# A change to a kernel

A Trainium2 kernel in raw Bass. Each change is traced through the code before it is run; then its result is given, and at the end why.

## The inputs

From the reference program:

~~~python
D_MODEL = 1024
BATCH = 1
SEQ = 512
DEPTH = 2
GRID_W = 64
CTX_LEN = 256
N_MIXERS = 2
EPS = 1e-6
NEG_INF = -1e30
GLA_HEADS = 4
GLA_DK = D_MODEL // 2
GLA_DV = D_MODEL
GLA_HK = GLA_DK // GLA_HEADS
GLA_HV = GLA_DV // GLA_HEADS
GLA_GATE_RANK = 16
GLA_GATE_NORM = 16.0
GLA_CHUNK = 64
GLA_IN = 2 * GLA_DK + 2 * GLA_DV + 2 * GLA_GATE_RANK
SWA_HEADS = 16
SWA_KV_HEADS = 2
SWA_HD = 64
SWA_WINDOW = 128
SWA_BLOCK = 128
SWA_Q = SWA_HEADS * SWA_HD
SWA_KV = SWA_KV_HEADS * SWA_HD
SWA_QKV = SWA_Q + 2 * SWA_KV
ROPE_THETA = 10000.0
FFN_HIDDEN = ((8 * D_MODEL + 3 * 256 - 1) // (3 * 256)) * 256
kernel_name = "hybrid_gla_swa_sink_prefix_dit"
f32 = jnp.float32
_drawn_inputs = setup_inputs
def setup_inputs(seed: int = 0) -> dict:
    key = jax.random.key(seed)
    ks = jax.random.split(key, 20)
    n_gla = (DEPTH + 1) // 2
    n_swa = DEPTH // 2
    D = D_MODEL
    def nrm(k, shape, s):
        return jax.random.normal(k, shape, f32) * s
    return {
        "x": nrm(ks[0], (BATCH, SEQ, D), 1.0),
        "c": nrm(ks[1], (BATCH, D), 1.0),
        "ctx": nrm(ks[2], (BATCH, CTX_LEN, D), 1.0),
        "c_ctx": nrm(ks[3], (D,), 1.0),
        "w_ada": nrm(ks[4], (DEPTH, D, 6 * D), 0.5 * D ** -0.5),
        "b_ada": nrm(ks[5], (DEPTH, 6 * D), 0.01),
        "norm_mix": 1.0 + nrm(ks[6], (DEPTH, D), 0.02),
        "norm_ffn": 1.0 + nrm(ks[7], (DEPTH, D), 0.02),
        "gla_w_in": nrm(ks[8], (n_gla, D, GLA_IN), D ** -0.5),
        "gla_w_gate_up": nrm(ks[9], (n_gla, 2, GLA_GATE_RANK, GLA_DK), GLA_GATE_RANK ** -0.5),
        "gla_b_gate_up": nrm(ks[10], (n_gla, 2, GLA_DK), 0.1),
        "gla_w_o": nrm(ks[11], (n_gla, GLA_DV, D), GLA_DV ** -0.5),
        "gla_o_norm": 1.0 + nrm(ks[12], (n_gla, GLA_HV), 0.02),
        "swa_w_qkv": nrm(ks[13], (n_swa, D, SWA_QKV), D ** -0.5),
        "swa_b_qkv": nrm(ks[14], (n_swa, SWA_QKV), 0.01),
        "swa_w_o": nrm(ks[15], (n_swa, SWA_Q, D), SWA_Q ** -0.5),
        "swa_sinks": nrm(ks[16], (n_swa, SWA_HEADS), 0.5),
        "ffn_w_in": nrm(ks[17], (DEPTH, D, 2 * FFN_HIDDEN), D ** -0.5),
        "ffn_w_out": nrm(ks[18], (DEPTH, FFN_HIDDEN, D), FFN_HIDDEN ** -0.5),
        "norm_final": 1.0 + nrm(ks[19], (D,), 0.02),
    }
def setup_inputs(seed=0):
    import zlib
    import numpy as np
    out = dict(_drawn_inputs(seed))
    spreads = {}
    factors = {'b_ada': 3.748,
     'norm_mix': 6.835,
     'norm_ffn': 6.624,
     'gla_b_gate_up': 6.378,
     'gla_o_norm': 8.0,
     'swa_b_qkv': 37.402,
     'swa_sinks': 8.0,
     'norm_final': 8.071}
    for name, (base, spread) in spreads.items():
        noise = np.random.default_rng([zlib.crc32(name.encode()), seed]).standard_normal(out[name].shape)
        drawn = base * np.exp(spread * noise) if base else spread * noise
        out[name] = __import__('jax').numpy.asarray(drawn.astype(out[name].dtype))
    for name, factor in factors.items():
        out[name] = (out[name] * factor).astype(out[name].dtype)
    return out
~~~

## The kernel

This version passes the check below. Parts that the changes do not touch are left out, as marked.

~~~python
import concourse.bass as bass
import numpy as np
from concourse import mybir
from concourse.alu_op_type import AluOpType as ALU
F32 = mybir.dt.float32
F32R = mybir.dt.float32r
BF16 = mybir.dt.bfloat16
I32 = mybir.dt.int32
U8 = mybir.dt.uint8
ACT = mybir.ActivationFunctionType
AX = mybir.AxisListType
P = 128
D = 1024
DC = D // P
LX, LC = 512, 256
T = LC + LX
TILES = T // P
CTX, LAT = (0, LC), (LC, T)
# ... lines 19 to 22 left out
GH, GK, GV = 4, 128, 256
# ... lines 24 to 27 left out
SH, HD, WB = 16, 64, 128
NB = LX // WB
NEG = -1e30
QK0, V0, R0, GO0, F0 = 0, 4, 8, 12, 16
FFN_SLABS = FC + 4 * len(PARTS)
KV0 = F0 + FFN_SLABS
# ... lines 34 to 36 left out
N_SLABS = F1 + FFN_SLABS
N_UNITS = 2 * 6 * D // 256 - 8
V_BADA, V_NMIX, V_NFFN, V_NFIN, V_BG, V_ON, V_BQ, V_C, V_CC = 0, 96, 112, 128, 136, 144, 146, 156, 164
NVEC = 172
def trunk(nc, x, c, ctx_in, c_ctx, w_ada, b_ada, norm_mix, norm_ffn, gla_w_in, gla_w_gate_up, gla_b_gate_up,
# ... lines 42 to 46 left out
    def at(name, offset, shape, dt=F32):
        size = int(np.prod(shape[1:])) * {F32: 4, F32R: 4, I32: 4, BF16: 2, U8: 1}[dt]
        assert base + offset + size <= nc.sbuf_usable_end, name
        return nc.alloc_sbuf_tensor_at(name, shape, dt, offset=base + offset)
    ROW = T * 4
    xT = at("xT", 0, [P, DC, T])
    H = DC * ROW
# ... lines 54 to 58 left out
    y_fin = at("y_fin", H, [P, DC, LX])
# ... lines 60 to 66 left out
    A = ADA + SLAB
# ... lines 68 to 73 left out
    q_st = at("q_st", A, [P, SH, LX], F32R)
    k_st = at("k_st", A + SH * LX * 4, [P, 2, 2, T], F32R)
    v_tok = at("v_tok", A + SH * LX * 4 + 4 * ROW, [P, TILES, P])
    y_out = at("y_out", A, [P, 4, D])
    TM = A + 2 * DC * ROW
    tmp = [at(f"tmp{j}", TM + j * ROW, [P, T]) for j in range(4)]
    sq = [at(f"sq{j}", TM + (4 + j) * ROW, [P, T]) for j in range(2)]
    ssq = at("ssq", TM + 6 * ROW, [P, T])
    dgl = at("dgl", TM + 7 * ROW, [P, TILES, P])
# ... lines 83 to 92 left out
    kend2 = at("kend2", TM + 6 * ROW, [P, 2, T])
    r_act = at("r_act", TM + 8 * ROW, [P, 2, T])
    S = at("S", TM + 10 * ROW, [P, 2, 2, GV])
    A_f = at("A_f", TM + 10 * ROW + 4096, [P, 3, P])
    A_b = at("A_b", TM + 10 * ROW + 5632, [P, 3, P])
    g_low = at("g_low", TM + 10 * ROW + 7168, [48, T])
    g_up = at("g_up", TM + 10 * ROW + 10240, [48, GH * GK])
    g_w = at("g_w", TM, [P, DC, P])
    g_wlo = at("g_wlo", TM, [P, DC, P], F32R)
# ... lines 102 to 107 stand in the diff
    sinT = at("sinT", TM + 35456, [P, LX])
    vT = at("vT", TM + 37504, [P, T])
    dgp = at("dgp", TM + 40576, [P, 2, P])
    ident_b = at("ident_b", TM + 41600, [P, P], BF16)
    m_prev = at("m_prev", TM + 41856, [P, P], BF16)
    m_next = at("m_next", TM + 42112, [P, P], BF16)
    off = [TM + 43008]
# ... lines 115 to 118 left out
    ident = small("ident", [P, P])
# ... lines 120 to 123 left out
    vec = small("vec", [P, NVEC])
    mods = small("mods", [P, 96, 2])
    cT = small("cT", [P, DC, 2])
    cT4 = small("cT4", [P, DC, 4], F32R)
    u_row = small("u_row", [4, 256])
    sel = small("sel", [4, 2])
    amul = small("amul", [P, DC, 2])
    std = small("std", [P, TILES])
    rstd = small("rstd", [P, TILES])
# ... lines 133 to 139 left out
    ps = nc.alloc_psum_tensor("ps", [P, 8 * 512], F32)
    def bank(b, lo=0, n=512):
        return ps[:, b * 512 + lo:b * 512 + lo + n]
    S67 = bank(6, 256, T)
    def sem(name):
        return nc.alloc_semaphore(name)
    in_vec, in_x, in_ada, in_gw, in_cos = sem("in_vec"), sem("in_x"), [sem(f"in_ada{j}") for j in range(8)], sem("in_gw"), sem("in_cos")
    in_w = [sem("in_w0"), sem("in_w1")]
    in_unit, out_done = sem("in_unit"), sem("out_done")
    whi_ok, wlo_ok, slab_done = sem("whi_ok"), sem("wlo_ok"), sem("slab_done")
    out_free = [sem("out_free0"), sem("out_free1")]
    ada_done, row_ok, turned, mod_ok = sem("ada_done"), sem("row_ok"), sem("turned"), sem("mod_ok")
    pre_done, pre_ok, uhi_ok, ulo_ok, c4h_ok, c4_ok, band_ok = (sem(s) for s in (
        "pre_done", "pre_ok", "uhi_ok", "ulo_ok", "c4h_ok", "c4_ok", "band_ok"))
    const_ok, resets_ok, vtp_done, vec_ok, c_ok, xt_done = sem("const_ok"), sem("resets_ok"), sem("vtp_done"), sem("vec_ok"), sem("c_ok"), sem("xt_done")
    x_ok, sq_ok, sum_ok, ssq_ok = sem("x_ok"), sem("sq_ok"), sem("sum_ok"), sem("ssq_ok")
    ss_done, std_ok, rs_ok, dg_ok, bc_done = sem("ss_done"), sem("std_ok"), sem("rs_ok"), sem("dg_ok"), sem("bc_done")
    amul_ok, t_ok, hh_ok, h_ok = sem("amul_ok"), sem("t_ok"), sem("hh_ok"), sem("h_ok")
    sg_ok, ah_ok, a_ok = sem("sg_ok"), sem("ah_ok"), sem("a_ok")
    gw_ok, gwh_ok, gwl_ok, gl_done, gl_ok = sem("gw_ok"), sem("gwh_ok"), sem("gwl_ok"), sem("gl_done"), sem("gl_ok")
    z_done, za_ok, ze_ok, zl_ok, zm_ok, ls_ok, cs_ok = (sem(s) for s in ("z_done", "za_ok", "ze_ok", "zl_ok", "zm_ok", "ls_ok", "cs_ok"))
    e1_ok, e2_ok, e3_ok, d3_ok, qd_ok, ke_ok, ki_ok = (sem(s) for s in ("e1_ok", "e2_ok", "e3_ok", "d3_ok", "qd_ok", "ke_ok", "ki_ok"))
    kt_done, kk_ok, a_done, am_ok, as_ok = (sem(s) for s in ("kt_done", "kk_ok", "a_done", "am_ok", "as_ok"))
    kv_done, s_ok, inter_done, core_done = (sem(s) for s in ("kv_done", "s_ok", "inter_done", "core_done"))
    osq_ok, f1_ok, f2_ok, goh_ok, go_ok = (sem(s) for s in ("osq_ok", "f1_ok", "f2_ok", "goh_ok", "go_ok"))
    y_ok, sw_ok, yc_ok, yr_ok, qh_ok, ql_ok, vb_ok, vt_done, vt_ok = (sem(s) for s in (
        "y_ok", "sw_ok", "yc_ok", "yr_ok", "qh_ok", "ql_ok", "vb_ok", "vt_done", "vt_ok"))
# ... lines 167 to 180 stand in the diff
        return ap.rearrange("p (m o) -> p m o", o=1).to_broadcast([ap.shape[0], ap.shape[1], n])
    def seg(b0, chunk, s):
        if chunk == 0:
            return ps[:, b0 * 512 + 256 + s[0]:b0 * 512 + 256 + s[1]]
        return bank(b0, 0, LC) if s == CTX else bank(b0 + 2)
# ... lines 186 to 192 left out
    def _(sp):
        def load_slab(n, i, pieces, kc=8):
            if n >= 2:
                sp.wait_ge(slab_done, n - 1 + 2 * i)
            for dst, src in pieces(n % 2):
                sp.dma_start(dst, src).then_inc(in_w[n % 2], 16)
# ... lines 199 to 211 left out
        def load_unit(a, i=0):
            if a == 0:
                sp.wait_ge(pre_done, 8)
            else:
                sp.wait_ge(ada_done, a + i)
# ... lines 217 to 219 left out
        with nc.allow_non_contiguous_dma(reason="small vectors"):
            sp.dma_start(vec_a[:, :], b_ada.rearrange("l (e p) -> (l e) p", p=P)).then_inc(in_vec, 16)
            r = 0
            for src in (norm_mix.rearrange("l (e p) -> (l e) p", p=P), norm_ffn.rearrange("l (e p) -> (l e) p", p=P),
# ... lines 224 to 228 left out
                sp.dma_start(vec_b[r:r + m, :], src).then_inc(in_vec, 16)
                r += m
            sp.dma_start(sinks[:, :], swa_sinks).then_inc(in_vec, 16)
        sp.dma_start(x_in[:, 0:2, :], ctx_in[0].rearrange("(a p) d -> p a d", p=P)).then_inc(in_x, 16)
        sp.dma_start(x_in[:, 2:TILES, :], x[0].rearrange("(a p) d -> p a d", p=P)).then_inc(in_x, 16)
# ... lines 234 to 236 left out
        for n in range(R0 + 4):
            load_slab(n, 0, cols(gla_w_in[0], n * 256))
            load_unit(n)
            if n == 2:
                sp.wait_ge(gw_ok, 1)
                with nc.allow_non_contiguous_dma(reason="16 gate columns"):
                    for g in range(2):
# ... lines 244 to 246 left out
                        sp.dma_start(g_up[32 * g:32 * g + RANK, :], gla_w_gate_up[0, g]).then_inc(in_gw, 16)
# ... lines 248 to 265 left out
        ffn(0, F0)
        sp.dma_start(cosT[:, :], rope_cos).then_inc(in_cos, 16)
        sp.dma_start(sinT[:, :], rope_sin).then_inc(in_cos, 16)
        load_slab(KV0, 0, cols(swa_w_qkv[0], 1024))
        for n in range(Q0, Q0 + 4):
            load_slab(n, 0, cols(swa_w_qkv[0], (n - Q0) * 256))
        for n in range(SO0, F1):
            load_slab(n, 0, cols(swa_w_o[0], (n - SO0) * 256))
# ... lines 274 to 279 stand in the diff
    def _(pool):
        ready = [0]
# ... lines 282 to 286 left out
        step(pool.memset(ident[:, :], 0.0))
        step(pool.affine_select(out=ident[:, :], in_=ident[:, :], compare_op=ALU.not_equal, fill=1.0, base=0,
# ... lines 289 to 301 left out
        pool.wait_ge(z_done, 2 * GH)
        pool.tensor_copy(ident_b[:, :], ident[:, :]).then_inc(band_ok, 1)
        done = 1
        for m, sgn in ((m_prev, 1), (m_next, -1)):
            pool.memset(m[:, :], 0.0).then_inc(band_ok, 1)
            pool.wait_ge(band_ok, done + 1)
# ... lines 308 to 313 stand in the diff
            return pe.matmul(o, w, r, start=start, stop=stop, skip_group_check=skip)
        def slab(n, i, rhs, segs, kc=8, before={}, k_wait=None, turns=None):
# ... lines 316 to 318 left out
            if n in FREE_BEFORE:
                m = FREE_BEFORE[n]
                pe.wait_ge(out_free[m % 2], m // 2 + 1)
            if n >= 2:
                pe.wait_ge(out_free[s], n // 2 + i)
# ... lines 324 to 343 left out
            return (lambda s: go[:, k // 2, 0, k % 2, s[0]:s[1]]), (lambda s: go[:, k // 2, 1, k % 2, s[0]:s[1]])
        def so_in(k):
# ... lines 346 to 357 stand in the diff
                                  k == DC - 1 and w is ada_lo)
# ... lines 359 to 367 stand in the diff
            for t in tiles:
                last = mm(bank(6, 8 + t, 1), lane[:, t * P:(t + 1) * P], ones[:, 0:1], True, True)
            last.then_inc(ss_done, 1)
        def spread(m, tiles, diag):
            pe.wait_ge(dg_ok, m + 1)
            if 0 in tiles:
                mm(bank(6, 256, 256), ones[:, :], diag(0, 2), True, True)
            mm(bank(7), ones[:, :], diag(2, TILES), True, True).then_inc(bc_done, 1)
# ... lines 376 to 378 left out
        pe.transpose(bank(7, 96, NVEC - 96), vec_b[:, :], ident[0:NVEC - 96, 0:NVEC - 96]).then_inc(vtp_done, 1)
        pe.wait_ge(in_x, 32)
        for ch in range(DC):
            if ch >= 2:
                pe.wait_ge(x_ok, ch - 1)
# ... lines 384 to 389 left out
        pe.wait_ge(x_ok, DC - 1)
        for j in range(9):
# ... lines 392 to 397 left out
            if j > 0:
                pe.wait_ge(pre_ok, j)
                for e in range(2):
                    last = mm(bank(0, 4 * j - 4 + 2 * e, 2), pre_row[0:2, 256 * (j - 1) + e * P:256 * (j - 1) + (e + 1) * P],
                              sel[0:2, :], True, True)
        last.then_inc(turned, 1)
        stats_no = [0]
        def norm(tiles):
            m = stats_no[0]
            stats_no[0] += 1
            statistics(m, tiles)
            spread(m, tiles, lambda a, b: dgl[:, a:b, :])
        def h_wait(l, per):
# ... lines 411 to 416 stand in the diff
        pe.wait_ge(gwl_ok, 1)
        pe.wait_ge(row_ok, V0)
        for k in range(DC):
            for j, (w, r) in enumerate(((g_whi, h_hi), (g_whi, h_lo), (g_wlo, h_hi))):
                for sg in BOTH:
                    last = mm(S67[:, sg[0]:sg[1]], w[:, k, :], r[:, k, sg[0]:sg[1]], k == 0 and j == 0,
                              k == DC - 1 and j == 2)
        last.then_inc(gl_done, 1)
        for n in range(V0, V0 + 4):
            s, b0 = n % 2, slab_banks(n)
            pe.wait_ge(wlo_ok, n + 1)
            pe.wait_ge(out_free[s], n // 2)
# ... lines 429 to 440 left out
        def gate_pre(h, d):
            if h > 0:
                pe.wait_ge(f2_ok, 2 * h) if d == 0 else pe.wait_ge(f1_ok, h)
            if d == 0:
                pe.wait_ge(mod_ok, R0 + 1 + h)
            elif h == 0:
                pe.wait_ge(out_free[1], V0 // 2 + 2)
            b = 6 if d == 0 else 3
            for sg in BOTH:
                o = ps[:, b * 512 + 256 + sg[0]:b * 512 + 256 + sg[1]]
                last = mm(o, g_up[32 * d:32 * d + RANK, h * GK:(h + 1) * GK], g_low[32 * d:32 * d + RANK, sg[0]:sg[1]],
                          True, True)
            last.then_inc(z_done, 1)
# ... lines 454 to 460 stand in the diff
                last = pe.transpose(ps[:, f:f + P], tmp[2 + d][:, t * P:(t + 1) * P], ident[:, :])
# ... lines 462 to 466 left out
        def core(h):
            pe.wait_ge(ki_ok, 2 * h + 2)
# ... lines 469 to 474 stand in the diff
                        last = mm(bank(3 + 2 * r + d, (t % 3) * P, P), ki(h, d, a, b), qd(h, d, a, b), True, True)
# ... lines 476 to 487 left out
            pe.wait_ge(out_free[h % 2], (R0 + h) // 2 + 1)
# ... lines 489 to 529 left out
        for n in range(GO0, F0):
            slab(n, 0, go_in, BOTH, k_wait=(lambda k: pe.wait_ge(go_ok, k + 1)) if n == GO0 else None,
# ... lines 532 to 564 left out
        pe.wait_ge(mod_ok, F0 + 1)
# ... lines 566 to 568 left out
        slab(KV0, 0, h_in, BOTH, k_wait=h_wait(2, 2))
# ... lines 570 to 616 left out
        def weighted(u):
            b, g, par = u // 4, (u // 2) % 2, u % 2
            lo, hi = keys(b)
            tiles = [0, 1] + list(range(lo // P, hi // P))
# ... lines 621 to 628 left out
        pe.wait_ge(ql_ok, 17)
# ... lines 630 to 642 left out
        for n in range(SO0, F1):
            if n == SO0:
                pe.wait_ge(ex_ok, NS)
                pe.wait_ge(pa_ok, NS)
                pe.wait_ge(so_ok, 8)
# ... lines 648 to 663 stand in the diff
            s = n % 2
            act.wait_ge(in_w[s], 32 * (n // 2 + 1) + 32 * i)
            act.activation(w_hi[s][:, 0:kc, :], w_raw[s][:, 0:kc, :], ACT.Copy).then_inc(whi_ok, 1)
        def unit_split(a, i=0):
            act.wait_ge(in_unit, 16 * (a + 1) + i * 16)
# ... lines 669 to 675 stand in the diff
            act.wait_ge(x_ok, m + 1)
            if m >= 2:
                act.wait_ge(sum_ok, m - 1)
            act.activation(sq[ch % 2][:, a:T], xT[:, ch, a:T], ACT.Square).then_inc(sq_ok, 1)
        def deviation(m, n_elems, t0=0):
            act.wait_ge(ss_done, m + 1)
            act.activation(std[:, t0:TILES], bank(6, 8 + t0, TILES - t0), ACT.Sqrt, bias=eps_t[:, 0:1],
                           scale=1.0 / n_elems).then_inc(std_ok, 1)
        def modulate(l, segs, sh):
            for ch in range(DC):
                for s in segs:
                    m = H_BASE[l] + ch * len(segs) + segs.index(s)
                    act.wait_ge(t_ok, m + 1)
                    act.activation(h_hi[:, ch, s[0]:s[1]], tmp[ch % 2][:, s[0]:s[1]], ACT.Identity,
                                   bias=mods[:, sh + ch, int(s == CTX):int(s == CTX) + 1]).then_inc(hh_ok, 1)
# ... lines 691 to 693 left out
        act.activation(cT[:, :, 1], vec[:, V_CC:V_CC + 8], ACT.Silu).then_inc(c_ok, 1)
        act.wait_ge(c_ok, 1)
        act.activation(cT4[:, :, 0:2], cT[:, :, :], ACT.Copy).then_inc(c4h_ok, 1)
        for ch in range(DC):
            squares("pre", ch, 0)
        for j in range(8):
            act.wait_ge(pre_done, j + 1)
            act.activation(pre_row[:, 256 * j:256 * (j + 1)], ps[0:2, (4 + j % 4) * 512:(4 + j % 4) * 512 + 256], ACT.Copy)\
               .then_inc(pre_ok, 1)
        split(0)
        deviation(0, D)
        BOTH = (CTX, LAT)
# ... lines 706 to 711 stand in the diff
                for s in BOTH:
                    f = 2 * n + ch
                    last = act.activation(gla_q[:, f % 4, f // 4, s[0]:s[1]], seg(b0, ch, s), ACT.Copy)
            last.then_inc(out_free[n % 2], 1)
            unit_row(n)
        act.wait_ge(in_gw, 64)
        act.activation(g_whi[:, :, :], g_w[:, :, :], ACT.Copy).then_inc(gwh_ok, 1)
        act.wait_ge(gl_done, 1)
# ... lines 720 to 725 stand in the diff
                m = 2 * h + d
                b = 6 if d == 0 else 3
# ... lines 728 to 731 left out
                act.activation(tmp[d][:, :], ps[:, b * 512 + 256:b * 512 + 1024], ACT.Abs,
                               bias=vec[:, V_BG + 4 * d + h:V_BG + 4 * d + h + 1]).then_inc(za_ok, 1)
            for d in range(2):
                act.wait_ge(za_ok, 2 * h + d + 1)
                act.activation(tmp[d][:, :], tmp[d][:, :], ACT.Exp, scale=-1.0).then_inc(ze_ok, 1)
            for d in range(2):
                act.wait_ge(ze_ok, 2 * h + d + 1)
                act.activation(tmp[d][:, :], tmp[d][:, :], ACT.Ln, bias=ones[:, 0:1]).then_inc(zl_ok, 1)
            for d in range(2):
                act.wait_ge(cs_ok, 2 * h + d + 1)
                e1, e2 = ((qd_f[:, :], ki_f[:, :]), (kend2[:, 0, :], kend2[:, 1, :]))[d]
# ... lines 743 to 748 stand in the diff
        def keys_in(h, d):
            m = 2 * h + d
# ... lines 751 to 753 left out
            act.activation(kend[:, d, :, :].rearrange("p t n -> p (t n)"), ps[:, b * 512 + 256:b * 512 + 1024], ACT.Copy).then_inc(kk_ok, 1)
        def head_tail(h):
            deviation(1 + h, GV)
            for v in range(2):
                act.wait_ge(f2_ok, 2 * h + v + 1)
                act.activation(go[:, h, 0, v, :], tmp[1 + 2 * v][:, :], ACT.Copy).then_inc(goh_ok, 1)
        for h in range(GH):
            n = R0 + h
# ... lines 762 to 765 left out
            act.wait_ge(slab_done, n + 1)
            for ch in range(2):
# ... lines 768 to 774 stand in the diff
            for v in range(2):
                last = act.activation(tmp[v][:, :], ps[:, 3 * 512 + v * T:3 * 512 + (v + 1) * T], ACT.Square)
            last.then_inc(osq_ok, 1)
# ... lines 778 to 783 stand in the diff
        deviation(5, D)
        def ffn(l, n0, segs):
            a = segs[0][0]
            n, u = n0, l * FC
            def up(n, i, u, fu, kc):
                split(n + 1, i, kc)
                if has_unit(n):
                    unit_split(n, i * 2)
# ... lines 792 to 796 left out
                act.wait_ge(out_free[s], n // 2 + 1 + i)
                act.activation(a_hi[:, bass.ds(fu, 1), a:T].rearrange("p o t -> p (o t)"), tmp[2 + s][:, a:T], ACT.Copy).then_inc(ah_ok, 1)
# ... lines 799 to 801 left out
            for part, (f0, fc) in enumerate(PARTS):
# ... lines 803 to 811 left out
                if part < 2:
                    with act.Fori(0, 2) as i:
                        for e in range(2):
                            split(n + e + 1, i)
                            if has_unit(n):
                                unit_split(n + e, i * 2)
                                unit_row(n + e, i * 2)
                else:
                    for e in range(4):
                        if n + e + 1 < N_SLABS:
                            split(n + e + 1, 0, fc if e < 3 else 8)
                        for ch in range(2):
                            squares(f"ffn{l}", 2 * e + ch, a)
                n += 4
# ... lines 826 to 843 stand in the diff
        last.then_inc(vb_ok, 1)
        act.wait_ge(yr_ok, 1)
        for g in range(2):
# ... lines 847 to 864 stand in the diff
            u, hh = i // 4, i % 4
            nb = keys_n(u // 4) // P
            act.wait_ge(tb_done, i + 1)
            bk = 4 + (2 * i + 1) % 3
            act.activation(pT[:, u % 2, 3:nb, hh * P:(hh + 1) * P],
                           bank(bk, 0, (nb - 3) * P).rearrange("p (a q) -> p a q", q=P), ACT.Copy).then_inc(pb_ok, 1)
        def out_hi(v):
            b, g = v // 2, v % 2
            act.wait_ge(pv_done, 2 * v + 2)
            act.activation(so_hi[:, 4 * g:4 * g + 4, b * WB:(b + 1) * WB],
                           bank(7).rearrange("p (a q) -> p a q", q=P), ACT.Copy).then_inc(soh_ok, 1)
        for i in range(64):
# ... lines 877 to 880 left out
            act.activation(pr[i % 3][:, 0:nk + 1], ps[:, (i % 2) * 1024:(i % 2) * 1024 + nk + 1], ACT.Exp,
                           bias=neg_max[:, i % 4:i % 4 + 1], scale=HD ** -0.5, accum_out=den[:, i % 4:i % 4 + 1])\
# ... lines 883 to 892 left out
        for n in range(SO0, F1):
            split(n + 1)
            for ch in range(2):
                squares("swa", 2 * (n - SO0) + ch, LC)
        deviation(7, D, 2)
# ... lines 898 to 905 stand in the diff
            s = n % 2
            dve.wait_ge(whi_ok, n + 1 + 2 * i)
            dve.tensor_tensor(w_lo[s][:, 0:kc, :], w_raw[s][:, 0:kc, :], w_hi[s][:, 0:kc, :].bitcast(F32),
                              ALU.subtract).then_inc(wlo_ok, 1)
        def sum_square(stage, ch, a, last):
            m = X_BASE[stage] + ch
# ... lines 912 to 914 left out
            else:
                dve.wait_ge(sum_ok, m)
                dve.tensor_tensor(ssq[:, a:T], ssq[:, a:T], sq[ch % 2][:, a:T], ALU.add).then_inc(sum_ok, 1)
# ... lines 918 to 920 left out
        def diagonal(m, dst, t0=0):
            dve.wait_ge(std_ok, m + 1)
            dve.reciprocal(rstd[:, t0:TILES], std[:, t0:TILES]).then_inc(rs_ok, 1)
            dve.wait_ge(rs_ok, m + 1)
            idb = ident[:, :].rearrange("p (o n) -> p o n", o=1).to_broadcast([P, TILES - t0, P])
            dve.tensor_tensor(dst, idb, v3(rstd[:, t0:TILES], P), ALU.mult).then_inc(dg_ok, 1)
        def normalise(l, m, segs, sc, nw, sh):
            dve.scalar_tensor_tensor(amul[:, :, :], mods[:, sc:sc + 8, :], 1.0, v3(vec[:, nw:nw + 8], 2),
                                     ALU.add, ALU.mult).then_inc(amul_ok, 1)
            diagonal(m, dgl[:, 0 if len(segs) == 2 else 2:TILES, :], 0 if len(segs) == 2 else 2)
            dve.wait_ge(amul_ok, l + 1)
            dve.wait_ge(bc_done, m + 1)
            items = [(ch, s) for ch in range(DC) for s in segs]
            def scaled(j):
# ... lines 935 to 938 left out
                dve.scalar_tensor_tensor(tmp[ch % 2][:, s[0]:s[1]], xT[:, ch, s[0]:s[1]], amul[:, ch, c_:c_ + 1],
                                         S67[:, s[0]:s[1]], ALU.mult, ALU.mult).then_inc(t_ok, 1)
            scaled(0)
            for j, (ch, s) in enumerate(items):
# ... lines 943 to 946 left out
                dve.scalar_tensor_tensor(h_lo[:, ch, s[0]:s[1]], tmp[ch % 2][:, s[0]:s[1]],
# ... lines 948 to 960 stand in the diff
            dve.wait_ge(slab_done, n + 1 + 2 * i)
            for ch in range(2):
                for sg in segs:
                    xs = xT[:, bass.ds(d0 + ch, 1), sg[0]:sg[1]].rearrange("p o t -> p (o t)")
                    last = dve.scalar_tensor_tensor(xs, seg(3 * s, ch, sg),
                                                    mods[:, bass.ds(gate + d0 + ch, 1), int(sg == CTX)],
                                                    xs, ALU.mult, ALU.add)
                if mark and ch == 0:
                    last.then_inc(x_ok, 1)
            if mark:
                last.then_inc(x_ok, 1)
                dve.wait_ge(x_ok, mark(n))
                dve.sem_inc(out_free[s], 1)
            else:
                last.then_inc(out_free[s], 1)
        dve.wait_ge(const_ok, N_CONST)
        dve.wait_ge(vtp_done, 1)
        dve.tensor_copy(vec[:, :], bank(7, 0, NVEC)).then_inc(vec_ok, 1)
# ... lines 979 to 982 left out
        dve.tensor_scalar(sinks[:, :], sinks[:, :], HD ** 0.5, None, ALU.mult).then_inc(sink_ok, 1)
        for ch in range(DC):
            dve.wait_ge(xt_done, ch + 1)
            f = (ch % 2) * 1024 + 256
            dve.tensor_copy(xT[:, ch, :], ps[:, f:f + T]).then_inc(x_ok, 1)
# ... lines 988 to 991 left out
        dve.tensor_tensor(cT4[:, :, 2:4], cT[:, :, :], cT4[:, :, 0:2].bitcast(F32), ALU.subtract).then_inc(c4_ok, 1)
        dve.wait_ge(turned, 1)
        dve.wait_ge(vec_ok, 1)
        dve.tensor_tensor(mods[:, 0:16, :], bank(0, 0, 32).rearrange("p (e m) -> p e m", m=2),
                          v3(vec[:, 0:16], 2), ALU.add).then_inc(mod_ok, 1)
        dve.wait_ge(mod_ok, 1)
        BOTH = (CTX, LAT)
        split(0)
        normalise(0, 0, BOTH, 8, V_NMIX, 0)
        dve.wait_ge(h_ok, 16)
# ... lines 1002 to 1016 stand in the diff
            for j in range(3):
# ... lines 1018 to 1023 stand in the diff
                b = 6 if d == 0 else 3
                dve.wait_ge(za_ok, 2 * h + d + 1)
                dve.tensor_scalar(tmp[2 + d][:, :], ps[:, b * 512 + 256:b * 512 + 1024],
                                  vec[:, V_BG + 4 * d + h:V_BG + 4 * d + h + 1], 0.0, ALU.add, ALU.min)\
                   .then_inc(zm_ok, 1)
            for d in range(2):
# ... lines 1030 to 1032 left out
                dve.tensor_tensor(tmp[2 + d][:, :], tmp[2 + d][:, :], tmp[d][:, :], ALU.subtract).then_inc(ls_ok, 1)
# ... lines 1034 to 1040 left out
                dve.tensor_tensor(tmp[2 + d][:, :].rearrange("p (n c) -> p n c", c=CHUNK),
                                  c3[:, :, e:e + 1].to_broadcast([P, NCH, CHUNK]), c3, ALU.subtract).then_inc(d3_ok, 1)
            for d in range(2):
                m = 2 * h + d
                q_to, k_to = ((qd_f[:, :], ki_f[:, :]), (q, k))[d]
                e1, e2 = ((qd_f[:, :], ki_f[:, :]), (kend2[:, 0, :], kend2[:, 1, :]))[d]
                dve.wait_ge(e3_ok, m + 1)
# ... lines 1048 to 1053 stand in the diff
                    dve.wait_ge(ki_ok, m)
                    dve.wait_ge(qd_ok, m + 1)
                dve.tensor_tensor(k_to, k, e2, ALU.mult).then_inc(ki_ok, 1)
        def mask_i(m):
            return m[:, :].bitcast(I32).rearrange("p (o n) -> p o n", o=1).to_broadcast([P, 3, P])
        def core(h):
            for r in range(2):
# ... lines 1061 to 1068 left out
                dve.tensor_tensor(tmp[3][:, 384 * r:384 * r + 384].rearrange("p (t n) -> p t n", n=P), A_f[:, :, :],
                                  A_b[:, :, :], ALU.add).then_inc(as_ok, 1)
            for s in range(11):
# ... lines 1072 to 1076 left out
                for d, order in enumerate((S_F, S_B)):
# ... lines 1078 to 1080 left out
                    else:
                        last = dve.scalar_tensor_tensor(S[:, d, s % 2, :], S[:, d, (s - 1) % 2, :],
                                                        dec[:, d, order[s]:order[s] + 1], kv, ALU.mult, ALU.add)
                last.then_inc(s_ok, 1)
        def head_sum(h):
            dve.wait_ge(osq_ok, h + 1)
            dve.tensor_tensor(tmp[0][:, :], tmp[0][:, :], tmp[1][:, :], ALU.add).then_inc(ssq_ok, 1)
            dve.wait_ge(ssq_ok, 2 + h)
            for v in range(2):
                last = dve.tensor_tensor(tmp[1 + 2 * v][:, :], ps[:, 3 * 512 + v * T:3 * 512 + (v + 1) * T],
# ... lines 1091 to 1097 stand in the diff
                dve.scalar_tensor_tensor(tmp[1 + 2 * v][:, :], tmp[1 + 2 * v][:, :], vec[:, V_ON + v:V_ON + v + 1],
                                         S67, ALU.mult, ALU.mult).then_inc(f2_ok, 1)
            for v in range(2):
                dve.wait_ge(goh_ok, 2 * h + v + 1)
                dve.tensor_tensor(go[:, h, 1, v, :], tmp[1 + 2 * v][:, :], go[:, h, 0, v, :].bitcast(F32),
                                  ALU.subtract).then_inc(go_ok, 1)
        for h in range(GH):
# ... lines 1105 to 1117 stand in the diff
            residual(n, 0, segs, gate, d0, lambda n: base_x + 2)
            for ch in range(2):
                sum_square(stage, d0 + ch, segs[0][0], d0 + ch == DC - 1)
            if unit:
# ... lines 1122 to 1127 stand in the diff
            n, u = n0, l * FC
            def up(n, i, u, fu, kc):
                split(n + 1, i, kc)
                if has_unit(n):
                    unit_split(n, i * 2)
# ... lines 1133 to 1137 left out
                last.then_inc(out_free[s], 1)
# ... lines 1139 to 1141 left out
                dve.tensor_tensor(lo, tmp[2 + s][:, a:T], hi.bitcast(F32), ALU.subtract).then_inc(a_ok, 1)
            normalise(2 * l + 1, m, segs, l * 48 + 32, V_NFFN + 8 * l, l * 48 + 24)
            for part, (f0, fc) in enumerate(PARTS):
# ... lines 1145 to 1155 left out
                if part < 2:
                    with dve.Fori(0, 2) as i:
                        for e in range(2):
# ... lines 1159 to 1162 left out
                            if has_unit(n):
                                store_unit(units_before(n) + e, i * 2)
                else:
                    for e in range(4):
                        if n + e + 1 < N_SLABS:
                            split(n + e + 1, 0, fc if e < 3 else 8)
                        plain(n + e, f"ffn{l}", 2 * e, l * 48 + 40, segs, False)
# ... lines 1170 to 1184 stand in the diff
        for g in range(2):
            for r in range(2):
# ... lines 1187 to 1208 stand in the diff
            nk = keys_n(i // 16)
            dve.wait_ge(sc_done, i + 1)
            dve.tensor_reduce(row_max[:, i % 4:i % 4 + 1], ps[:, (i % 2) * 1024:(i % 2) * 1024 + nk + 1], AX.X, ALU.max)\
               .then_inc(mx_ok, 1)
            dve.wait_ge(mx_ok, i + 1)
            dve.tensor_scalar(neg_max[:, i % 4:i % 4 + 1], row_max[:, i % 4:i % 4 + 1], -(HD ** -0.5), None, ALU.mult)\
# ... lines 1215 to 1223 left out
        def out_lo(v):
            b, g = v // 2, v % 2
            dve.wait_ge(soh_ok, v + 1)
            dst = (slice(None), slice(4 * g, 4 * g + 4), slice(b * WB, (b + 1) * WB))
            dve.tensor_tensor(so_lo[dst], bank(7).rearrange("p (a q) -> p a q", q=P), so_hi[dst].bitcast(F32),
                              ALU.subtract).then_inc(so_ok, 1)
        maxima(0)
        for i in range(64):
# ... lines 1232 to 1234 left out
            dve.reciprocal(rden[:, i % 4:i % 4 + 1], den[:, i % 4:i % 4 + 1]).then_inc(rd_ok, 1)
# ... lines 1236 to 1245 left out
        out_lo(7)
        for n in range(SO0, F1):
# ... lines 1248 to 1258 stand in the diff
    from concourse.bass_utils import run_bass_kernel_spmd
    nc = bacc.Bacc("TRN2", target_bir_lowering=False, num_devices=1)
# ... lines 1261 to 1281 left out
~~~

## The check

Each version is built for the chip and then run in the instruction-level simulator with its race detector on. The run must end, and the outputs must be finite and agree with the reference within bounds. A version can fail by a data race, a semaphore race, a deadlock, NaN or inf, wrong values, a read of memory that it has not written, or a refusal by the build. The simulator fills memory that was never written with NaN and refuses most reads of bytes that still belong to an earlier tile.

## Change 1, to the kernel above

~~~diff
--- before.py
+++ after.py
@@ -102,6 +102,9 @@
     g_whi = at("g_whi", TM + 4096, [P, DC, P], F32R)
     y_rot = at("y_rot", TM, [P, T])
     y_sw = at("y_sw", TM + ROW, [P, LX])
+    q_rot = [at("q_rot0", TM, [P, LX]), at("q_rot1", TM + 5120, [P, LX]),
+             at("q_rot2", TM + 9216, [P, LX])]
+    q_sw = [at("q_sw0", TM + ROW, [P, LX]), at("q_sw1", TM + 7168, [P, LX]), at("q_sw2", TM + 11264, [P, LX])]
     pr = [at(f"pr{j}", TM + ROW + 2048 + j * 2592, [P, 648]) for j in range(3)]
     pT = at("pT", TM + 12928, [P, 2, 5, 512])
     cosT = at("cosT", TM + 33408, [P, LX])
@@ -167,14 +170,22 @@
     sink_ok, sc_done, mx_ok, nm_ok, ex_ok, rd_ok, pn_ok = (sem(s) for s in ("sink_ok", "sc_done", "mx_ok", "nm_ok", "ex_ok", "rd_ok", "pn_ok"))
     ta_done, tb_done, pa_ok, pb_ok, pv_done, soh_ok, so_ok = (sem(s) for s in (
         "ta_done", "tb_done", "pa_ok", "pb_ok", "pv_done", "soh_ok", "so_ok"))
-    yf_ok, yt_done, yo_ok = sem("yf_ok"), sem("yt_done"), sem("yo_ok")
+    yf_ok, yt_done, yo_ok, yd_ok = sem("yf_ok"), sem("yt_done"), sem("yo_ok"), sem("yd_ok")
     X_BASE = {"pre": 0, "gla": 8, "ffn0": 16, "swa": 24, "ffn1": 32}
     H_BASE = {0: 0, 1: 16, 2: 32, 3: 48}
     def units_before(n):
         return min(n, N_UNITS)
+    def whole(a):
+        return R0 <= a < GO0
+    def unit_bank(a):
+        return 5 if whole(a) else 6
+    def splits_before(a):
+        return a if a < R0 else a - GH
     def has_unit(n):
         return n < N_UNITS
     FREE_BEFORE = {9: 8, 10: 9, 11: 10, 12: 11}
+    def y_bank(t, ch):
+        return ((3, 4), (5, 7), (0, 1), (2, 6))[t][ch // 4]
     def slab_banks(n):
         return 0 if R0 <= n < GO0 else 3 * (n % 2)
     def v3(ap, n):
@@ -274,6 +285,7 @@
         ffn(1, F1)
         for t in range(4):
             sp.wait_ge(yo_ok, t + 1)
+            sp.wait_ge(yd_ok, t + 1)
             sp.dma_start(out[0, t * P:(t + 1) * P, :], y_out[:, t, :]).then_inc(out_done, 16)
         sp.wait_ge(out_done, 64)
     @block.gpsimd
@@ -308,6 +320,10 @@
             pool.affine_select(out=m[:, :], in_=m[:, :], compare_op=ALU.is_ge, fill=NEG, base=0,
                                pattern=[[sgn, P]], channel_multiplier=-sgn).then_inc(band_ok, 1)
             done += 2
+        for ch in range(DC):
+            pool.wait_ge(x_ok, X_BASE["ffn1"] + ch + 1)
+            pool.tensor_scalar(y_fin[:, ch, :], xT[:, ch, LC:T], vec[:, V_NFIN + ch:V_NFIN + ch + 1], None, ALU.mult)\
+                .then_inc(yf_ok, 1)
     @block.tensor
     def _(pe):
         def mm(o, w, r, start, stop, skip=False):
@@ -346,12 +362,12 @@
             return (lambda s: so_hi[:, k, s[0] - LC:s[1] - LC]), (lambda s: so_lo[:, k, s[0] - LC:s[1] - LC])
         def unit(a, i=0):
             pe.wait_ge(mod_ok, a + 1 + i)
-            if a < F0:
+            if whole(a):
                 pe.wait_ge(in_unit, 16 * (a + 1) + i * 16)
                 for k in range(DC):
                     last = mm(ps[0:2, 6 * 512:6 * 512 + 256], cT[:, k, :], ada_w[:, k, :], k == 0, k == DC - 1)
             else:
-                pe.wait_ge(ulo_ok, a - F0 + 1 + i)
+                pe.wait_ge(ulo_ok, splits_before(a) + 1 + i)
                 for k in range(DC):
                     for w in (ada_hi, ada_lo):
                         last = mm(ps[0:4, 6 * 512:6 * 512 + 256], cT4[:, k, :], w[:, k, :], k == 0 and w is ada_hi,
@@ -359,9 +375,9 @@
             last.then_inc(ada_done, 1)
         def unit_turn(a, i=0):
             pe.wait_ge(row_ok, a + 1 + i)
-            m = 2 if a < F0 else 4
+            m = 2 if whole(a) else 4
             for e in range(2):
-                last = mm(bank(6, 2 * e, 2), u_row[0:m, e * P:(e + 1) * P], sel[0:m, :], True, True)
+                last = mm(bank(unit_bank(a), 2 * e, 2), u_row[0:m, e * P:(e + 1) * P], sel[0:m, :], True, True)
             last.then_inc(turned, 1)
         def statistics(m, tiles, lane=ssq):
             pe.wait_ge(ssq_ok, m + 1)
@@ -411,6 +427,7 @@
             return lambda k: pe.wait_ge(h_ok, H_BASE[l] + per * (k + 1))
         norm(range(TILES))
         BOTH = (CTX, LAT)
+        pe.wait_ge(c4_ok, 1)
         for n in range(QK0, QK0 + 4):
             slab(n, 0, h_in, BOTH, k_wait=h_wait(0, 2) if n == 0 else None, turns=n - 1 if n > 0 else None)
             unit(n)
@@ -454,7 +471,7 @@
         def k_turn(h, d):
             pe.wait_ge(ke_ok, 2 * h + d + 1)
             if d == 0:
-                pe.wait_ge(mod_ok, R0 + 2 + h)
+                pe.wait_ge(row_ok, R0 + 1 + h)
             b = 6 if d == 0 else 3
             for t in range(TILES):
                 f = b * 512 + 256 + t * P
@@ -469,6 +486,8 @@
             pe.wait_ge(qd_ok, 2 * h + 2)
             pe.wait_ge(kk_ok, 2 * h + 2)
             for r in range(2):
+                if r == 1:
+                    pe.wait_ge(mod_ok, R0 + 2 + h)
                 for d in range(2):
                     for t in range(3 * r, 3 * r + 3):
                         a, b = t * P, (t + 1) * P
@@ -648,16 +667,21 @@
             slab(n, 0, so_in, (LAT,))
         norm(range(2, TILES))
         ffn(1, F1, (LAT,), 1)
-        norm(range(2, TILES))
-        for t in range(4):
-            if t == 0:
-                pe.wait_ge(yf_ok, 8)
-            if t >= 2:
-                pe.wait_ge(yo_ok, t - 1)
-            for ch in range(DC):
-                last = pe.transpose(ps[:, (t % 2) * 1024 + ch * P:(t % 2) * 1024 + (ch + 1) * P],
-                                    y_fin[:, ch, t * P:(t + 1) * P], ident[:, :])
-            last.then_inc(yt_done, 1)
+        def result(tiles, chunks):
+            for ch in chunks:
+                pe.wait_ge(yf_ok, ch + 1)
+                for t in tiles:
+                    last = pe.transpose(bank(y_bank(t, ch), ch % 4 * P, P), y_fin[:, ch, t * P:(t + 1) * P],
+                                        ident[:, :])
+            return last
+        result((0, 1), range(6))
+        pe.wait_ge(out_free[0], (N_SLABS + 1) // 2)
+        result((2,), range(6))
+        result((3,), range(4))
+        statistics(stats_no[0], range(2, TILES))
+        result((0, 1, 2), (6, 7)).then_inc(yt_done, 1)
+        pe.wait_ge(std_ok, stats_no[0] + 1)
+        result((3,), range(4, DC)).then_inc(yt_done, 1)
     @block.scalar
     def _(act):
         def split(n, i=0, kc=8):
@@ -669,7 +693,7 @@
             act.activation(ada_hi[:, :, :], ada_w[:, :, :], ACT.Copy).then_inc(uhi_ok, 1)
         def unit_row(a, i=0):
             act.wait_ge(ada_done, a + 1 + i)
-            m = 2 if a < F0 else 4
+            m = 2 if whole(a) else 4
             act.activation(u_row[0:m, :], ps[0:m, 6 * 512:6 * 512 + 256], ACT.Copy).then_inc(row_ok, 1)
         def squares(stage, ch, a):
             m = X_BASE[stage] + ch
@@ -706,6 +730,7 @@
         modulate(0, BOTH, 0)
         for n in range(QK0, QK0 + 4):
             split(n + 1)
+            unit_split(n)
             act.wait_ge(slab_done, n + 1)
             b0 = slab_banks(n)
             for ch in range(2):
@@ -720,6 +745,7 @@
         act.activation(g_low[:, :], ps[0:48, 6 * 512 + 256:8 * 512], ACT.Copy).then_inc(gl_ok, 1)
         for n in range(V0, V0 + 4):
             split(n + 1)
+            unit_split(n)
             unit_row(n)
         def decays(h):
             for d in range(2):
@@ -743,6 +769,8 @@
                 act.activation(e1, tmp[d][:, :], ACT.Exp, scale=1 / GATE_NORM).then_inc(e1_ok, 1)
                 act.wait_ge(d3_ok, 2 * h + d + 1)
                 act.activation(tmp[2 + d][:, :], tmp[2 + d][:, :], ACT.Exp, scale=1 / GATE_NORM).then_inc(e3_ok, 1)
+                if d == 1:
+                    unit_row(R0 + h)
                 act.activation(e2, tmp[d][:, :], ACT.Exp, scale=-1 / GATE_NORM).then_inc(e2_ok, 1)
                 ends = tmp[d][:, :].rearrange("p (n c) -> p n c", c=CHUNK)[:, :, (CHUNK - 1) * (1 - d)]
                 act.activation(dec[:, d, :], ends, ACT.Exp, scale=1 / GATE_NORM)
@@ -768,7 +796,6 @@
                 for s in BOTH:
                     last = act.activation(r_act[:, ch, s[0]:s[1]], seg(0, ch, s), ACT.Silu)
             last.then_inc(out_free[n % 2], 1)
-            unit_row(n)
             keys_in(h, 0)
             keys_in(h, 1)
             act.wait_ge(inter_done, 11 * (h + 1))
@@ -778,6 +805,7 @@
         head_tail(3)
         for n in range(GO0, F0):
             split(n + 1)
+            unit_split(n)
             for ch in range(2):
                 squares("gla", 2 * (n - GO0) + ch, 0)
             unit_row(n)
@@ -826,18 +854,18 @@
         ffn(0, F0, BOTH)
         deviation(6, D)
         modulate(2, BOTH, 48)
-        def rotate_in(n, ch, s, dst, bias, m):
+        def rotate_in(n, ch, s, dst, sw, bias):
             src = seg(3 * (n % 2), ch, s)
             act.activation(dst, src, ACT.Identity, bias=vec[:, bias:bias + 1])
             lat = seg(3 * (n % 2), ch, LAT)
             for q in range(4):
                 o, r = 32 * q, 32 * (q ^ 1)
-                last = act.activation(y_sw[o:o + 32, :], lat[r:r + 32, :], ACT.Identity,
+                last = act.activation(sw[o:o + 32, :], lat[r:r + 32, :], ACT.Identity,
                                       bias=vec[r:r + 32, bias:bias + 1])
             return last
         split(Q0)
         act.wait_ge(slab_done, KV0 + 1)
-        rotate_in(KV0, 0, (0, T), y_rot[:, :], V_BQ + 8, 0).then_inc(y_ok, 1)
+        rotate_in(KV0, 0, (0, T), y_rot[:, :], y_sw[:, :], V_BQ + 8).then_inc(y_ok, 1)
         for s in BOTH:
             last = act.activation(vT[:, s[0]:s[1]], seg(3 * (KV0 % 2), 1, s), ACT.Identity,
                                   bias=vec[:, V_BQ + 9:V_BQ + 10])
@@ -847,18 +875,21 @@
             for r in range(2):
                 last = act.activation(k_st[64 * r:64 * r + 64, 0, g, :], y_rot[64 * g:64 * g + 64, :], ACT.Copy)
         last.then_inc(qh_ok, 1)
+        def high(f):
+            act.wait_ge(yr_ok, 2 + f)
+            for r in range(2):
+                act.activation(q_st[64 * r:64 * r + 64, 2 * f + r, :], q_rot[f % 3][64 * r:64 * r + 64, :], ACT.Copy)\
+                   .then_inc(qh_ok, 1)
         for n in range(Q0, Q0 + 4):
             split(n + 1)
             act.wait_ge(slab_done, n + 1)
             for ch in range(2):
                 f = 2 * (n - Q0) + ch
-                act.wait_ge(ql_ok, 1 + 2 * f)
-                last = rotate_in(n, ch, LAT, y_rot[:, 0:LX], V_BQ + f, f)
-                last.then_inc(y_ok, 1)
-                act.wait_ge(yr_ok, 2 + f)
-                for r in range(2):
-                    act.activation(q_st[64 * r:64 * r + 64, 2 * f + r, :], y_rot[64 * r:64 * r + 64, 0:LX], ACT.Copy)\
-                       .then_inc(qh_ok, 1)
+                act.wait_ge(ql_ok, max(2 * f - 3, 1))
+                rotate_in(n, ch, LAT, q_rot[f % 3][:, :], q_sw[f % 3], V_BQ + f).then_inc(y_ok, 1)
+                if f > 0:
+                    high(f - 1)
+        high(7)
         def keys_n(b):
             return 256 + (min(b + 2, NB) - max(b - 1, 0)) * WB
         def part_b(i):
@@ -898,8 +929,9 @@
         ffn(1, F1, (LAT,))
         deviation(8, D, 2)
         for t in range(4):
-            act.wait_ge(yt_done, t + 1)
-            act.activation(y_out[:, t, :], ps[:, (t % 2) * 1024:(t % 2 + 1) * 1024], ACT.Copy).then_inc(yo_ok, 1)
+            act.wait_ge(rs_ok, 9)
+            act.wait_ge(yt_done, 1 + t // 3)
+            act.activation(y_out[:, t, 0:512], bank(y_bank(t, 0)), ACT.Copy, scale=rstd[:, 2 + t:3 + t]).then_inc(yo_ok, 1)
     @block.vector
     def _(dve):
         def split(n, i=0, kc=8):
@@ -948,13 +980,13 @@
                                          mods[:, sh + ch, c_:c_ + 1], h_hi[:, ch, s[0]:s[1]].bitcast(F32),
                                          ALU.add, ALU.subtract).then_inc(h_ok, 1)
         def unit_split(a, i=0):
-            dve.wait_ge(uhi_ok, a - F0 + 1 + i)
+            dve.wait_ge(uhi_ok, splits_before(a) + 1 + i)
             dve.tensor_tensor(ada_lo[:, :, :], ada_w[:, :, :], ada_hi[:, :, :].bitcast(F32), ALU.subtract)\
                .then_inc(ulo_ok, 1)
         def store_unit(a, i=0):
             dve.wait_ge(turned, a + 2 + i)
             e = 16 + 2 * a + i * 2
-            dve.tensor_tensor(mods[:, bass.ds(e, 2), :], bank(6, 0, 4).rearrange("p (e m) -> p e m", m=2),
+            dve.tensor_tensor(mods[:, bass.ds(e, 2), :], bank(unit_bank(a), 0, 4).rearrange("p (e m) -> p e m", m=2),
                               v3(vec[:, bass.ds(V_BADA + e, 2)], 2), ALU.add).then_inc(mod_ok, 1)
         def residual(n, i, segs, gate, d0, mark):
             s = n % 2
@@ -1002,15 +1034,15 @@
         dve.memset(g_w[:, :, :], 0.0).then_inc(gw_ok, 1)
         for n in range(QK0, QK0 + 4):
             split(n + 1)
+            unit_split(n)
             if n == QK0 + 3:
                 dve.wait_ge(gwh_ok, 1)
                 dve.tensor_tensor(g_wlo[:, :, :], g_w[:, :, :], g_whi[:, :, :].bitcast(F32), ALU.subtract)\
                    .then_inc(gwl_ok, 1)
             store_unit(n)
-        dve.memset(A_f[:, :, :], 0.0)
-        dve.memset(A_b[:, :, :], 0.0)
         for n in range(V0, V0 + 4):
             split(n + 1)
+            unit_split(n)
             dve.wait_ge(slab_done, n + 1)
             h = n - V0
             b0 = slab_banks(n)
@@ -1018,6 +1050,8 @@
                 last = dve.tensor_copy(gla_v[:, h, 6 + 2 * j:8 + 2 * j, :].rearrange("p t n -> p (t n)"), bank(b0 + j))
             last.then_inc(out_free[n % 2], 1)
             store_unit(n)
+        dve.memset(A_f[:, :, :], 0.0)
+        dve.memset(A_b[:, :, :], 0.0)
         def decays(h):
             q, k = gla_q[:, h, 0, :], gla_q[:, h, 1, :]
             for d in range(2):
@@ -1048,6 +1082,8 @@
                 dve.tensor_tensor(tmp[2 + d][:, :], k, tmp[2 + d][:, :], ALU.mult).then_inc(ke_ok, 1)
                 dve.wait_ge(e1_ok, m + 1)
                 dve.scalar_tensor_tensor(q_to, q, GK ** -0.5, e1, ALU.mult, ALU.mult).then_inc(qd_ok, 1)
+                if d == 1:
+                    store_unit(R0 + h)
                 dve.wait_ge(e2_ok, m + 1)
                 if d == 1:
                     dve.wait_ge(ke_ok, m + 1)
@@ -1091,7 +1127,6 @@
                                          r_act[:, v, :], ALU.mult)
             last.then_inc(f1_ok, 1)
         def head_tail(h):
-            diagonal(1 + h, tmp[2][:, :].rearrange("p (t n) -> p t n", n=P))
             dve.wait_ge(bc_done, 2 + h)
             dve.wait_ge(f1_ok, h + 1)
             for v in range(2):
@@ -1105,13 +1140,14 @@
             n = R0 + h
             if h > 0:
                 head_sum(h - 1)
+                diagonal(h, tmp[2][:, :].rearrange("p (t n) -> p t n", n=P))
             split(n + 1)
             if h > 0:
                 head_tail(h - 1)
             decays(h)
-            store_unit(n)
             core(h)
         head_sum(3)
+        diagonal(4, tmp[2][:, :].rearrange("p (t n) -> p t n", n=P))
         head_tail(3)
         def plain(n, stage, d0, gate, segs, unit):
             base_x = X_BASE[stage] + d0
@@ -1122,6 +1158,7 @@
                 store_unit(units_before(n))
         for n in range(GO0, F0):
             split(n + 1)
+            unit_split(n)
             plain(n, "gla", 2 * (n - GO0), 16, BOTH, True)
         def ffn(l, m, n0, segs):
             a = segs[0][0]
@@ -1170,15 +1207,15 @@
                 n += 4
         ffn(0, 5, F0, BOTH)
         normalise(2, 6, BOTH, 48 + 8, V_NMIX + 8, 48)
-        def turn_halves(f, y):
+        def turn_halves(f, y, sw):
             dve.wait_ge(y_ok, f + 1)
             dve.tensor_tensor(y, y, cosT[:, :], ALU.mult)
-            dve.tensor_tensor(y_sw[:, :], y_sw[:, :], sinT[:, :], ALU.mult).then_inc(yc_ok, 1)
+            dve.tensor_tensor(sw[:, :], sw[:, :], sinT[:, :], ALU.mult).then_inc(yc_ok, 1)
             dve.wait_ge(yc_ok, f + 1)
-            dve.tensor_tensor(y, y, y_sw[:, :], ALU.add).then_inc(yr_ok, 1)
+            dve.tensor_tensor(y, y, sw[:, :], ALU.add).then_inc(yr_ok, 1)
         split(Q0)
         dve.wait_ge(in_cos, 32)
-        turn_halves(0, y_rot[:, LC:T])
+        turn_halves(0, y_rot[:, LC:T], y_sw)
         dve.wait_ge(vb_ok, 1)
         dve.sem_inc(out_free[KV0 % 2], 1)
         dve.wait_ge(qh_ok, 1)
@@ -1187,22 +1224,26 @@
                 last = dve.tensor_tensor(k_st[64 * r:64 * r + 64, 1, g, :], y_rot[64 * g:64 * g + 64, :],
                                          k_st[64 * g:64 * g + 64, 0, g, :].bitcast(F32), ALU.subtract)
         last.then_inc(ql_ok, 1)
+        def low(f):
+            for r in range(2):
+                dve.wait_ge(qh_ok, 2 + 2 * f + r)
+                dve.tensor_tensor(q_st[64 * (1 - r):64 * (1 - r) + 64, 2 * f + r, :],
+                                  q_rot[f % 3][64 * r:64 * r + 64, :],
+                                  q_st[64 * r:64 * r + 64, 2 * f + r, :].bitcast(F32), ALU.subtract)\
+                   .then_inc(ql_ok, 1)
         for n in range(Q0, Q0 + 4):
             split(n + 1)
             for ch in range(2):
                 f = 2 * (n - Q0) + ch
-                turn_halves(1 + f, y_rot[:, 0:LX])
+                turn_halves(1 + f, q_rot[f % 3][:, :], q_sw[f % 3])
                 if ch == 1:
                     dve.sem_inc(out_free[n % 2], 1)
-                for r in range(2):
-                    dve.wait_ge(qh_ok, 2 + 2 * f + r)
-                    dve.tensor_tensor(q_st[64 * (1 - r):64 * (1 - r) + 64, 2 * f + r, :],
-                                      y_rot[64 * r:64 * r + 64, 0:LX],
-                                      q_st[64 * r:64 * r + 64, 2 * f + r, :].bitcast(F32), ALU.subtract)\
-                       .then_inc(ql_ok, 1)
+                if f > 0:
+                    low(f - 1)
                 if n == Q0 and ch == 1:
                     dve.wait_ge(vt_done, 1)
                     dve.tensor_copy(v_tok[:, :, :].rearrange("p t n -> p (t n)"), S67).then_inc(vt_ok, 1)
+        low(7)
         def keys_n(b):
             return 256 + (min(b + 2, NB) - max(b - 1, 0)) * WB
         def maxima(i):
@@ -1248,11 +1289,13 @@
             split(n + 1)
             plain(n, "swa", 2 * (n - SO0), 48 + 16, (LAT,), False)
         ffn(1, 7, F1, (LAT,))
-        diagonal(8, dgl[:, 2:TILES, :], 2)
-        dve.wait_ge(bc_done, 9)
-        for ch in range(DC):
-            dve.scalar_tensor_tensor(y_fin[:, ch, :], xT[:, ch, LC:T], vec[:, V_NFIN + ch:V_NFIN + ch + 1], bank(7),
-                                     ALU.mult, ALU.mult).then_inc(yf_ok, 1)
+        dve.wait_ge(std_ok, 9)
+        dve.reciprocal(rstd[:, 2:TILES], std[:, 2:TILES]).then_inc(rs_ok, 1)
+        dve.wait_ge(rs_ok, 9)
+        for t in range(4):
+            dve.wait_ge(yt_done, 1 + t // 3)
+            dve.tensor_scalar(y_out[:, t, 512:1024], bank(y_bank(t, 4)), rstd[:, 2 + t:3 + t], None, ALU.mult)\
+               .then_inc(yd_ok, 1)
     block_cm.__exit__(None, None, None)
 def kernel(**inputs):
     import concourse.bacc as bacc
~~~

### Trace

1. The diff in order.
 - `q_rot[0..2]`, `q_sw[0..2]`: new SBUF views at TM.
 - `yd_ok`: new semaphore. `whole`, `unit_bank`, `splits_before`, `y_bank`: helpers.
 - SP: an added `yd_ok` wait before each output DMA.
 - Pool: eight `tensor_scalar` into `y_fin`, incrementing `yf_ok`.
 - PE: split units for a<8 and a>=12; turns to bank 5 for a in 8..11; `k_turn` waits `row_ok`; `core` waits `mod_ok` before r=1; the tail becomes `result(...)`.
 - ACT: `unit_split` in three loops; `unit_row(R0+h)` inside `decays`; rotated Q path; scaled output copy.
 - DVE: `unit_split` added, memsets of `A_f`/`A_b` moved, `store_unit` and `diagonal` moved, Q path, second half of the output.

2. Q buffers. ROW = 768*4 = 3072. Relative to TM: q_rot0 0..2048, q_sw0 3072..5120, q_rot1 5120..7168, q_sw1 7168..9216, q_rot2 9216..11264, q_sw2 11264..13312. `pT` starts at 12928 and `pr` at 5120, so they overlap. Can attention write them early? PE does `pe.wait_ge(ql_ok, 17)`; `ql_ok` is 1 from K plus 2*8, so 17 follows `low(7)`. Every read is over by then.

3. Is slot reuse guarded? ACT waits `ql_ok >= max(2f-3, 1)`. At f=0..2 this is 1, after K's last read of `y_rot`. At f=3 it is 3, meaning `low(0)` has finished with slot 0. At f=7 it is 11 = 1+2*5, after `low(4)`, same slot 1. `high(f)` waits `yr_ok` 2+f, `low(f)` waits `qh_ok` 2+2f+r. Cycle check: ACT runs rotate 0, rotate 1, high 0; DVE runs turn 0, turn 1, low 0; rotate 3 needs low 0, which precedes DVE's turn 2. No cycle. `out_free` is signalled after `y_ok` for ch 1, so ACT's PSUM reads are done.

4. Split units. `splits_before` gives 0..7 for a=0..7 and 8 for a=12, matching the order of `unit_split` calls. In the printed order PE waits `ulo_ok`, so `ada_w` has been read by ACT and DVE before `ada_done` lets SP reload it. `c4_ok` covers `cT4`. The placement of `ada_hi`/`ada_lo` is in left-out lines and no claim is made about it. The row written is 4 high for these units, read with `sel[0:4]`.

5. Units 8..11. The turn now lands in bank 5, `unit_row` still reads bank 6. `k_turn(h,0)` writes banks 6 and 7 after `row_ok` R0+1+h, so ACT has left bank 6. Who else holds bank 5? Earlier head outputs occupy banks 3..5 and are read for `f1_ok`; `gate_pre(h,1)` waits `f1_ok`, and ACT's `unit_row` comes after `d3_ok` of both directions, hence after it. `core` touches banks 3,4 at r=0 and 5,6 at r=1, where `mod_ok` R0+2+h now waits for the store. DVE's early store needs `turned`, whose producer needs `row_ok`, given after `e3`. That needs only earlier DVE work.

6. `diagonal` moved before `split(n+1)`: it needs `std_ok` from ACT, whose split needs no later DVE instruction. Order holds. `rs_ok` counts m=0..8, so 9 at the end is right.

7. Pool's `y_fin`. For chunk ch it waits `x_ok` 33+ch, the same value at which the squares read the finished chunk. Slab completion on PE is in order, so all up slabs of the last FFN are over. SBUF operands only, legal for Pool.

8. Tail banks. FFN_HIDDEN = 2816, so 22 up slabs and 3*4 down slabs: FFN_SLABS = 34. F0=16, KV0=50, Q0=51, SO0=55, F1=59, N_SLABS = 93. This agrees with `out_free[0]` being the last slab's semaphore, waited to (93+1)//2 = 47. The last four slabs are 89..92 with d0 = 0,2,4,6. `slab_banks` is 3*(n%2). With LAT only, `seg(b0,0,LAT)` is words b0*512+512..+1024, bank b0+1; chunk 1 is `bank(b0 + 2)`. Slabs 90 and 92 use banks 1,2; slabs 89 and 91 use banks 4,5.

9. Which result writes meet these? `y_bank`: t=0 banks 3,4; t=1 banks 5,7; t=2 banks 0,1; t=3 banks 2,6. Banks 0, 1, 2 follow `out_free[0] >= 47`: closed. Bank 4 is first written at ch=4, after `yf_ok` 5, from `x_ok` 37, the residual of slab 91 chunk 0, which read bank 4: closed. Bank 6 for t=3 follows `std_ok` 9: closed.

10. Bank 5: the first trip of `result((0, 1), range(6))` has ch=0, waits `yf_ok >= 1`, and at t=1 transposes into `bank(5, 0, 128)`. `yf_ok` 1 follows `x_ok` 33, slab 89's first chunk. DVE reads bank 5 for slab 91 chunk 1 in `residual(91)`, just before `x_ok` 38. What orders that read before the transpose? PE issues it after slab 92, which waits `out_free[0] >= 46`, slab 90's release. Slab 92's `w_lo` comes from DVE's `split(n + e + 1)`, but in the loop `split(92)` precedes `plain(91)`. ACT's `split(92)` comes after squares 2 and 3 only. SP's load of 92 waits on `slab_done`, a PE signal. No printed line waits for `out_free[1]` at 46 or `x_ok` 38 before the transposes of ch 0..3 into bank 5; `yf_ok` 6 is met only at ch=5.

11. The removed `norm(range(2, TILES))` carried a protecting wait: its `statistics` waits on `ssq_ok`, following every residual. Now `statistics` comes after these transposes. PE writing bank 5 while DVE may read it also meets the PSUM page of the Trainium skill: two engines on one bank and quadrant collide, and the chip does not arbitrate. Slab 92's matmuls usually give DVE time, but that is timing, not an order.

12. Output reads: ACT takes banks 3,5,0,2 and DVE 4,7,1,6, after `yt_done` 1 or 2; the DMA waits both `yo_ok` and `yd_ok`. These close. The forecast is an unordered PE write and DVE read of bank 5 at the tail, reported by the race detector; the remaining doubt is an unseen wait in the left-out slab lines.

Verdict before the run: it fails with a data race (chance of passing: 22 in 100).

### Result

The version failed with a data race.

~~~text
PsumBankConflict: PSUM bank conflict (core 0): PE WRITE(ps) and the earlier DVE READ(ps) both use PSUM bank 5, partitions 0-31, and nothing orders them: the earlier instruction is DVE instruction #1143 and engine PE is only synchronized with DVE instructions through #1141.
Prior Instruction I-12438 : DVE TensorScalarPtr out=[dt.float32@xT_49_set+4096:[[6144, 128], [1, 512]]] in=[dt.float32@ps_set+2560:[[4096, 128], [1, 512]], dt.float32@mods_130_set+186:[[192, 128], [2, 1]], dt.float32@xT_49_set+4096:[[6144, 128], [1, 512]]] op0=AluOpType.mult reverse0=False op1=AluOpType.add reverse1=False apply_transpose=False is_tensor_scalar_addr=False is_scalar_tensor_tensor=True is_tensor_tensor_scan=False negate_second_output=False  update:S[x_ok]++1
Current Instruction I-7954 :  PE Matmult out=[dt.float32@ps_set+2560:[[4096, 128], [1, 128]]] in=[dt.float32@ident_124_set:[[128, 128], [1, 128]], dt.float32@y_fin_55_set+128:[[4096, 128], [1, 128]]] start_tensor_calc=True stop_tensor_calc=True is_transpose=True tile_size=(128, 128) tile_position=(0, 0) 
~~~

## Trying a fix

Step 10 found it: PE's WRITE at `ps` word 2560, bank 5, is tile 1's chunk 0 transpose. DVE #1143 reads that bank for slab 91's chunk 5 (`xT`+4096); PE is synchronized only through #1141. PE needs slab 91's release, `out_free[1]` at 46.

~~~diff
--- before.py
+++ after.py
@@ -675,4 +675,5 @@
                                         ident[:, :])
             return last
+        pe.wait_ge(out_free[1], N_SLABS // 2)
         result((0, 1), range(6))
         pe.wait_ge(out_free[0], (N_SLABS + 1) // 2)
~~~

Slab 91 is the last odd slab, and its release is number 91 // 2 + 1 = 46 = 93 // 2. DVE gives it after waiting for `x_ok` 38, so its reads of banks 4 and 5 precede every transpose. DVE needs nothing from the transposes to give it, so no cycle arises. Banks 0 to 2 keep their own wait. The remaining risk is a later tail fault, such as a bank 6 order or a wrong output, that the stop at bank 5 hid. Chance of passing: 88 in 100.

The patched version passed the check.

The run confirms that PE's transposes are now ordered behind DVE's read of bank 5, and no fault hid behind it; the patched version was not run on a chip. The patch cures the fault, with slightly more order than needed: tile 0's chunks 0 to 3 go to bank 3, which the last residuals do not read, and now wait too.

## Why change 1 failed

The rule is that a transpose into a PSUM bank has to be ordered after the last access by another engine to that bank and quadrant, here DVE's read, and not only after the chunk that it transposes is ready. It comes from the check's message and from the PSUM page of the Trainium skill: a PE write and a DVE read on one bank and quadrant at once raise `PSUM_COLLISION` without arbitration. By that page an overlap ends the run with status 1004, and the colliding reads mostly get wrong data.

Before the change, `statistics` waited on `ssq_ok` and the transposes on `yf_ok` 8.

The trace in hindsight. Steps 10 and 11 decided it, and both hold on the pair that raced.

One detail in step 10 is loose. It says "after squares 2 and 3 only", but ACT's `split(92)` follows squares 0 to 3; the conclusion is unaffected.

Slab numbers such as 91, and the slab count 93, rest on left-out lines for `FC`, `PARTS`, `Q0`, `SO0` and `F1`. The patched version's pass agrees with them but does not show those lines.

The failing run settles the open doubt about an unseen wait in the left-out slab lines: none ordered the pair. Step 4 left the placement of `ada_hi`/`ada_lo` open; the patched version's run raised no complaint there. The trace named no second fault, and none showed.

To carry over. When a PE write is moved earlier or into another PSUM bank, find the last access by another engine to each bank and quadrant that it writes, and check that something orders that access before the first write. A wait for the write's own input need not do so.
